# Forward pass of a transformer stack with attention, mixer and feed-forward layers

A Trainium2 kernel in Tile, and a series of changes to it. Each change is traced through the code, then its result is given.

The kernel keeps the 512 by 1024 activations `x` on chip and, for its matmuls, splits operands into a high and a low `F32R` part, multiplied in three passes into eight PSUM banks. `Weights` streams the weight blocks in one fixed order: `load` issues DMAs on `nc.sync`, whose order is the written order under `tc.manual_schedule(engines={SP})`, `_split` makes the pairs five units ahead of use, and `done` frees a unit and calls `fill`. Three `raw` slots hold loaded blocks, and `lent` sends some blocks to borrowed buffers: place 1 to one spare tile, place 2 to two `y` tiles and `gb[:, 1]`. `Blocks` computes feed-forward column pairs with a seven-product scheme whose scratch `z` and `u` alternate between `gb[:, 0]` with `gb[:, 1, :512]` and a further tile with `gb[:, 1, 512:]`. Semaphores are generated from the accesses in code order, and a pool slot is handed on once all accesses to its tile are over.

## The inputs

The reference program's inputs, by name, type and shape:

~~~text
x: float32 [1, 512, 1024]
a_w_qkv: float32 [1, 1024, 3072]
a_lambda: float32 [1, 4, 64]
a_subln_g: float32 [1, 128]
a_w_o: float32 [1, 1024, 1024]
kv_w: float32 [1024, 2048]
b_w_q: float32 [1, 1024, 1024]
b_rel_bias: float32 [1, 16, 513]
b_w_o: float32 [1, 1024, 1024]
ln_g: float32 [2, 2, 1024]
ln_b: float32 [2, 2, 1024]
ffn_w_in: float32 [2, 1024, 5632]
ffn_w_out: float32 [2, 2816, 1024]
pre_mix_g_2: float32 [1, 1024]
w_in_2: float32 [1, 1024, 2576]
gmlp_ln_g_2: float32 [1, 512]
gmlp_ln_b_2: float32 [1, 512]
gmlp_ws_2: float32 [1, 4, 128, 128]
gmlp_bs_2: float32 [1, 4, 128]
gmlp_out_g_2: float32 [1, 512]
gla_gate_w_2: float32 [1, 16, 256]
gla_gate_b_2: float32 [1, 256]
gla_out_g_2: float32 [1, 512]
w_out_2: float32 [1, 1024, 1024]
post_mix_g_2: float32 [1, 1024]
pre_ff_g_2: float32 [1, 1024]
w_ff1_2: float32 [1, 1024, 4096]
w_ff2_2: float32 [1, 4096, 1024]
post_ff_g_2: float32 [1, 1024]
~~~

## The kernel

This version passes the check below. Parts that the changes do not touch are left out, as marked.

~~~python
import math
from contextlib import ExitStack
import numpy as np
import concourse.bass as bass
import concourse.tile as tile
from concourse import mybir
from concourse._compat import with_exitstack
F32 = mybir.dt.float32
F32R = mybir.dt.float32r
AF = mybir.ActivationFunctionType
OP = mybir.AluOpType
AX = mybir.AxisListType
PE, SP = mybir.EngineType.PE, mybir.EngineType.SP
PSUM = bass.MemoryType.PSUM
S, D = 512, 1024
NT = S // 128
KT = D // 128
FF, FF2 = 2816, 4096
ALPHA = 4 ** 0.25
LAMBDA_INIT = 0.8 - 0.6 * math.exp(-0.3 * 0)
NEG = float(np.finfo(np.float32).min)
EPS_LN, EPS_2 = 1e-5, 1e-6
A_ORDER = (0, 8, 1, 2, 3, 9, 4, 5, 10, 6, 7, 11)
B_ORDER = A_ORDER
A_RATE, B_RATE = (3.6, 28, 2.0), (2.0, 54, 1.25)
A_PRIO, B_PRIO = None, 40
DELAY = 3
BB = 2
WO2, AT = (4, 4, 0, 0), ((0, 4), (0, 4), (0, 2))
TAIL, SPARE = (6, 7), ((11, 12), (10, 11, 12, 14))
TWO, LENT2 = 12, {"a": (0, 1, 0, 1), "b": (0, 1, 0, 1)}
FAST, FAST1 = range(4, 22), range(4, 14)
def _rope():
    inv = np.float32(10000.0) ** (-np.arange(0, 64, 2, dtype=np.float32) / np.float32(64))
    ang = inv[:, None].astype(np.float32) * np.arange(S, dtype=np.float32)[None, :]
    c, s = np.cos(ang).astype(np.float32), np.sin(ang).astype(np.float32)
    return np.concatenate([c, c, c, c]), np.concatenate([-s, s, -s, s])
class Weights:
    def __init__(self, nc, raw, pairs, specs, units, lent, n_raw, n_pairs):
        self.nc, self.raw, self.pairs, self.specs, self.units, self.lent = nc, raw, pairs, specs, units, lent
        self.room, self.n_pairs, self.lender = [n_raw, 1, 3], n_pairs, [None, None]
        self.loaded, self.split, self.released = 0, 0, 0
        self.r, self.p, self.extra, self.added = {}, {}, set(), set()
    def load(self, parts=0):
        i = self.loaded
        src, (a, b), n, c = self.specs[i]
        place = self.lent.get(i, 0)
        t = self.lender[place - 1]() if place else self.raw.tile([128, 1024], F32, name="wraw")
        v = t[:, c:c + a * b].rearrange("p (a b) -> p a b", a=a)
        if n is not None:
            self.nc.gpsimd.memset(t[:, :a * b], 0.0)
            v = v[:, :, :n]
        self.r[i] = t
        self.loaded += 1
        self.room[place] -= 1
        if parts:
            part = lambda a, m: a[:, m * a.shape[1] // parts:(m + 1) * a.shape[1] // parts]
            return lambda m: self.nc.sync.dma_start(part(v, m), part(src, m))
        self.nc.sync.dma_start(v, src)
    def _used(self, i):
        self.room[self.lent.get(i, 0)] += 1
        return self.r.pop(i)
    def _source(self, i, part):
# ... lines 64 to 94 left out
        def more():
            tt(a11, a22, a11, op=OP.subtract)
            tt(a12, a12, a11, op=OP.subtract)
        return self._used(i)[:, :], more
    def _split(self, pool, steps=1, name=None):
# ... lines 100 to 102 left out
        if name:
            both = pool.tile([128, 2048], F32, name=name).bitcast(F32R)
            hi, lo = both[:, :1024], both[:, 1024:]
        else:
            hi = pool.tile([128, 1024], F32R, name="whi")
            lo = pool.tile([128, 1024], F32R, name="wlo")
        n = a * b // steps
        def step(steps):
            for s in steps:
                sl = slice(s * n, (s + 1) * n)
# ... lines 113 to 125 left out
    def _loads(self):
        while self.loaded < len(self.specs) and self.room[self.lent.get(self.loaded, 0)]:
            self.load()
    def ahead(self, pool, n, name=None):
        for _ in range(n):
            self.extra.add(self.split)
            self._split(pool, name=name)
        self._loads()
    def fill(self, steps=0):
        if steps:
            return self._split(self.pairs, steps)
        while self.split < min(self.released + self.n_pairs + len(self.extra), len(self.units)):
            self._split(self.pairs)
        self._loads()
    def get(self, i):
        return self.p[i]
    def done(self, i):
        del self.p[i]
        assert i == self.released, (i, self.released)
        self.extra.discard(i)
        self.released += 1
        self.fill()
@with_exitstack
def body(ctx, tc, ins, out, stop=None, dbg=None):
    nc = tc.nc
    ts = lambda i: slice(i * 128, (i + 1) * 128)
    def bcast(src, n):
        return bass.AP(tensor=src.tensor, offset=src.offset, ap=[[0, 128], [1, n]])
    def cols(w, r0, nk, c0, n):
        ld = w.shape[-1]
        return bass.AP(tensor=w.tensor, offset=w.offset + r0 * ld + c0, ap=[[ld, 128], [128 * ld, nk], [1, n]])
    specs, units, lent, at = [], [], {}, {}
    def spec(key, w, r0, nk, c0, n, pad=None, unit=True):
        if unit:
            at[key] = len(units)
            units.append((len(specs), None))
        specs.append((cols(w, r0, nk, c0, n), (nk, pad or n), n if pad else None, 0))
    def spec_pair(key, w, c0, c1, fast):
        if fast:
            for part in range(4):
                at[key, part] = len(units)
                units.append((len(specs), part))
        for m, c in ((1, c1), (0, c0)) if fast else ((0, c0), (1, c1)):
            if fast and key[-1] >= 7 and len(specs) % 4 == 0:
                lent[len(specs)] = 1
            spec((key, "one", m), w, 0, 8, c, 128, unit=not fast)
    def rows(key, w, n):
        for k in range(n):
            spec((key, k), w, 128 * k, 1, 0, D)
    wqkv = ins["a_w_qkv"]
    for n in A_ORDER:
        if n < 8:
            for w in (0, 1) if n == 0 else (1, 0):
                spec(("aq" if w == 0 else "ak", n), wqkv, 0, 8, 1024 * w + 128 * n, 128)
        else:
            for s in range(2):
                spec(("av", n - 8, s), wqkv, 512 * s, 4, 2048 + 256 * (n - 8), 256)
    rows("awo", ins["a_w_o"], 8)
    def ffn_specs(l):
        w = ins["ffn_w_in"][l]
        for f in range(22):
            spec_pair(("f", l, f), w, 128 * f, FF + 128 * f, f in FAST)
        rows(("fo", l), ins["ffn_w_out"][l], 22)
    ffn_specs(0)
# ... lines 190 to 209 left out
    for f in range(16):
        spec_pair(("f1", f), ins["w_ff1_2"], 256 * f, 256 * f + 128, f in FAST1)
    w, added = ins["w_ff2_2"], set()
    def spec_two(key, q, kind, transfer):
        for n in range(2):
            at[key, kind, q, n] = len(units)
            if n in transfer:
                added.add(len(units))
            units.append((len(specs), kind + str(n)))
        for odd in (0, 1) if kind == "a" else (1, 0):
            c = 512 if kind == "a" and odd else 0
            if LENT2[kind][(2 * q + odd) % 4] and (kind == "b" or q > 1):
                lent[len(specs)] = 2
            specs.append((cols(w, 256 * q + 128 * odd, 1, c, 1024 - c), (1, 1024 - c), None, c))
    for q in range(TWO):
        spec_two("f2", q, "a", (0, 1) if q % 2 else (0,))
    second = []
    for q in range(TWO):
        second.append(("b", q))
        spec_two("f2", q, "b", (0,))
        if q % 3 == 2 and 2 * TWO + 2 * (q // 3) + 2 <= 28:
            for k in range(2 * TWO + 2 * (q // 3), 2 * TWO + 2 * (q // 3) + 2):
                second.append(("one", k))
                spec(("f2", k), w, 128 * k, 1, 0, D)
    tail_f2 = [k for k in range(2 * TWO, 32) if ("one", k) not in second]
    for k in tail_f2:
        spec(("f2", k), w, 128 * k, 1, 0, D)
    const = ctx.enter_context(tc.tile_pool(name="const", bufs=1))
    raw = ctx.enter_context(tc.tile_pool(name="raw", bufs=3))
    pairs = ctx.enter_context(tc.tile_pool(name="pairs", bufs=5))
    small = ctx.enter_context(tc.tile_pool(name="small", bufs=4))
    psum = ctx.enter_context(tc.tile_pool(name="psum", bufs=8, space=PSUM))
    dram = ctx.enter_context(tc.tile_pool(name="dram", bufs=1, space=bass.MemoryType.DRAM))
    ctx.enter_context(tc.manual_schedule(engines={SP}))
    ones = const.tile([128, 1], F32, name="ones")
    mhalf = const.tile([128, 8], F32, name="mhalf")
    x = [const.tile([128, D], F32, name=f"x{t}") for t in range(NT)]
    xh = const.tile([128, KT, S], F32R, name="xh")
    xl = const.tile([128, KT, S], F32R, name="xl")
    W = Weights(nc, raw, pairs, specs, units, lent, 3, 5)
    W.added = added
    def load_x(t):
        nc.sync.dma_start(x[t], ins["x"][0, ts(t), :])
    def half_x(t, c):
        sl = slice(512 * c, 512 * c + 512)
        nc.sync.dma_start(x[t][:, sl], ins["x"][0, ts(t), sl])
    half_x(0, 0)
    half_x(0, 1)
    first = W.load(2)
    first(0)
    half_x(1, 0)
    half_x(1, 1)
    first(1)
    W.load()
    load_x(2)
    load_x(3)
    W.load()
    ident = const.tile([128, 128], F32, name="ident")
    nc.gpsimd.memset(ident, 1.0)
    nc.gpsimd.affine_select(ident, ident, pattern=[[-1, 128]], compare_op=OP.is_equal, fill=0.0, base=0,
                            channel_multiplier=1)
    nc.vector.memset(ones, 1.0)
    nc.vector.memset(mhalf, -0.5)
    gb = const.tile([128, 2, D], F32, name="gb")
    def rsqrt(r, v, scale, eps):
        n = v.shape[-1]
        u = small.tile([128, 8], F32, name="rs_in")
        nc.vector.tensor_scalar(u[:, :n], v, scale, eps, op0=OP.mult, op1=OP.add)
        nc.gpsimd.tensor_tensor(r, u[:, :n], mhalf[:, :n], op=OP.pow)
    def passes(ps, lhs, rhs, first, last, lsel, rsel):
        for n, (a, b) in enumerate(((0, 0), (0, 1), (1, 0))):
            nc.tensor.matmul(ps, lhs[a][lsel], rhs[b][rsel], start=first and n == 0, stop=last and n == 2)
    def bank(*shape):
        return psum.tile([128, *(shape or (512,))], F32, name="ps")
    def load_gb(g, b=None):
        nc.sync.dma_start(gb[:, 0], bcast(g, D))
        if b is not None:
            nc.sync.dma_start(gb[:, 1], bcast(b, D))
    def transposed(t, y=None):
        y = x[t] if y is None else y
        for c in range(2):
            p = bank(4, 128)
            for k in range(4):
                nc.tensor.transpose(p[:, k, :], y[:, ts(4 * c + k)], ident)
            hi, lo = (w[:, 4 * c:4 * c + 4, ts(t)] for w in (xh, xl))
            nc.scalar.activation(hi, p, AF.Copy)
            nc.vector.tensor_tensor(lo, p, hi.bitcast(F32), op=OP.subtract)
    def layer_norm(t, banks):
        st = small.tile([128, 8], F32, name="ln_st")
        for c in range(2):
            y = x[t][:, c * 512:(c + 1) * 512]
            nc.vector.scalar_tensor_tensor(y, y, ALPHA, banks[c], op0=OP.mult, op1=OP.add, accum_out=st[:, c:c + 1])
        nc.vector.tensor_scalar(st[:, 2:3], st[:, 0:1], st[:, 1:2], -1.0 / D, op0=OP.add, op1=OP.mult)
        for c in range(2):
            y = x[t][:, c * 512:(c + 1) * 512]
            nc.scalar.activation(banks[c], y, AF.Square, bias=st[:, 2:3], accum_out=st[:, 3 + c:4 + c])
        for c in range(2):
            sl = slice(c * 512, (c + 1) * 512)
            y = x[t][:, sl]
            nc.vector.scalar_tensor_tensor(y, y, st[:, 2:3], gb[:, 0, sl], op0=OP.add, op1=OP.mult)
        nc.vector.tensor_scalar(st[:, 5:6], st[:, 3:4], st[:, 4:5], 1.0 / D, op0=OP.add, op1=OP.mult)
        rsqrt(st[:, 6:7], st[:, 5:6], 1.0, EPS_LN)
        for c in range(2):
            sl = slice(c * 512, (c + 1) * 512)
            y = x[t][:, sl]
            nc.vector.scalar_tensor_tensor(y, y, st[:, 6:7], gb[:, 1, sl], op0=OP.mult, op1=OP.add)
    todo = {}
    def later(slot, f, *a):
        todo.setdefault(slot, []).append((f, a))
    def run_slots(stream=(), rate=(0, 0, 0), prio=None):
        stream, spent, quota = list(stream), 0.0, 0.0
        for slot in range(max(todo) + 1):
            quota += rate[0] if slot < rate[1] else rate[2]
            units = []
            while stream and spent < quota:
                cost, f = stream.pop(0)
                spent += cost
# ... lines 327 to 338 left out
    class Out:
        def __init__(self, key, order, operand):
            self.key, self.order, self.operand = key, list(order), operand
            self.banks, self.act, self.ran = {}, {}, set()
        def __call__(self, k, t, halves=(0, 1)):
            if t not in self.banks:
                self.banks[t] = [bank(), bank()]
            if k not in self.act:
                self.act[k] = self.operand(k)
            w = W.get(at[self.key, k])
            act = self.act[k]
            first, last = k == self.order[0], k == self.order[-1]
            for n, (a, b) in enumerate(((0, 0), (0, 1), (1, 0))):
                for c in halves:
                    nc.tensor.matmul(self.banks[t][c], act[a][:, ts(t)], w[b][:, 0, c * 512:(c + 1) * 512],
                                     start=first and n == 0, stop=last and n == 2,
                                     skip_group_check=self.order[0] < 0)
        def done(self, k):
            W.done(at[self.key, k])
    def out_phase(o, finish, after, tail, spare=None, last=None):
        head = [k for k in o.order[:-tail] if k >= 0 and k not in o.ran]
        for n, k in enumerate(head):
            if spare and n in spare[0]:
                spare[1]()
            for t in range(NT):
                o(k, t)
            o.done(k)
        for t in range(NT):
            if last and t == NT - 1:
                return last(o, o.order[-tail:])
            for n, k in enumerate(o.order[-tail:]):
                o(k, t)
                if t == NT - 1:
                    o.done(k)
                if t >= 2 and n == tail // 2 - 1:
                    after(t - 2)
            finish(t, o.banks[t])
    def two_parts(o, key, n_two, second, view, slots, tmp, z5):
# ... lines 377 to 381 left out
        def split(b, name, v):
            hi, lo = slots(b, name)
            nc.scalar.activation(hi, v, AF.Copy)
            tt(lo, v, hi.bitcast(F32), op=OP.subtract)
            parts[b, name] = hi, lo
        def blocks(b):
            v = view(b)
            return [v[:, :, tile, half] for half in range(2) for tile in range(2)]
        def first(b):
            (a11, a12, a21, a22), (s1, s2) = blocks(b), tmp
            tt(s1, a21, a22, op=OP.add)
# ... lines 393 to 398 left out
            tt(a11, a12, s2, op=OP.subtract)
        def then(b):
            a11, a12, a21, a22 = blocks(b)
            split(b, "A12", a12)
            split(b, "S4", a11)
            split(b, "A22", a22)
        def product(unit, half, q, name, t0, c, begin):
            w, act = W.get(at[unit]), parts[q // 2, name]
            for m in range(2):
                for n, (i, j) in enumerate(((0, 0), (0, 1), (1, 0))):
                    nc.tensor.matmul(o.banks[t0 + m][c], act[i][:, q % 2, ts(m)], w[j][:, 4 * half:4 * half + 4],
                                     start=begin and n == 0, stop=False, skip_group_check=True)
# ... lines 411 to 434 left out
        for kind, q in second:
            if kind == "one":
# ... lines 437 to 439 left out
                continue
            if q % 2 == 0 and q + 2 < n_two:
                then(q // 2 + 1)
            product((key, "b", q, 0), 0, q, "A12", 0, 0, False)
            product((key, "b", q, 0), 1, q, "S4", 0, 1, False)
            W.done(at[key, "b", q, 0])
            product((key, "b", q, 1), 0, q, "A22", 2, 0, False)
            W.done(at[key, "b", q, 1])
    def out_units(o):
        ks = [(t, k) for t in range(2) for k in range(5)] + [(t, k) for k in (5, 6) for t in range(2)]
        return [(1.3, lambda k=k, t=t: o(k, t)) for t, k in ks]
# ... lines 451 to 459 left out
            if n == at0:
                after(0)
            if n == at1:
                after(1)
        finish(3, o.banks[3])
    def in_tiles(keys, evac, lead=0, tails=(), fast=None, side={}):
        def run(key, p, a, b):
            w = W.get(at[key])
            for k in range(KT):
                passes(p[:, a:b], w, (xh, xl), k == 0, k == KT - 1, (slice(None), k), (slice(None), k, slice(a, b)))
        early = [bank() for _ in keys[:lead]]
        for n, key in enumerate(keys[:lead]):
            run(key, early[n], 0, 256)
            if n < len(tails):
                for f in tails[n]:
                    f()
        n = 0
        for key in keys:
            if key[-1] == "pair":
                fast(n, key[0])
                n += 1
            else:
                p = early[n] if n < lead else bank()
                run(key, p, 256 if n < lead else 0, 512)
                W.done(at[key])
                evac(n, p)
            for f in side.get(n, ()):
                f()
            n += 1
    def pair_keys(key, fast):
        return [(key, "pair")] if fast else [(key, "one", m) for m in range(2)]
    class Blocks:
        def __init__(self, f, th, tl, z):
            self.f, self.t, self.n, self.z = f, (th, tl), 0, z
        def steps(self):
            tt = nc.vector.tensor_tensor
            f, half = self.f, (slice(0, 256), slice(256, 512))
            (b11, b12), (b21, b22) = ([f[j][:, :, h] for h in half] for j in range(2))
            def whole(j, h):
                sl = (slice(None), slice(4 * j, 4 * j + 4), half[h])
                tt(f[j][:, :, half[h]], xh[sl].bitcast(F32), xl[sl].bitcast(F32), op=OP.add)
            def parts(j, h):
                hi, lo = (t[:, j, :, half[h]] for t in self.t)
                v = f[j][:, :, half[h]]
                nc.scalar.activation(hi, v, AF.Copy)
                tt(lo, v, hi.bitcast(F32), op=OP.subtract)
            sub = lambda d, a, b: (lambda: tt(d, a, b, op=OP.subtract))
            return [lambda: whole(0, 0), lambda: whole(0, 1), sub(b11, b12, b11), lambda: whole(1, 1),
                    lambda: parts(0, 0), sub(b12, b22, b12), lambda: whole(1, 0), sub(b22, b22, b11),
                    lambda: parts(0, 1), sub(b21, b21, b22), lambda: parts(1, 0), lambda: parts(1, 1)]
        def __call__(self, key, after_t=None):
            a, b, c, d = (bank(2, 256) for _ in range(4))
            quarter = lambda t: t.rearrange("p (a b) -> p a b", b=256)
            if not self.n:
                self.z = [(quarter(gb[:, 0]), quarter(gb[:, 1, :512])), (quarter(self.z()), quarter(gb[:, 1, 512:]))]
            z, u = self.z[self.n % 2]
            self.n += 1
            def product(part, h, dst, src, j, right):
                w = W.get(at[key, part])
                for k in range(4):
                    sel = (slice(None), 4 * j + k) if src[0] is xh else (slice(None), j, k)
                    passes(dst, w, src, k == 0, k == 3, (slice(None), 4 * h + k),
                           (*sel, slice(256 * right, 256 * right + 256)))
            X, T, tt = (xh, xl), self.t, nc.vector.tensor_tensor
            product(0, 0, c[:, 1], T, 1, 0)
            W.done(at[key, 0])
            product(1, 0, d[:, 0], X, 0, 0)
            nc.scalar.activation(z[:, 1], d[:, 0], AF.Copy)
            product(1, 1, a[:, 0], X, 1, 0)
            W.done(at[key, 1])
            product(2, 0, b[:, 1], T, 0, 1)
            product(2, 1, b[:, 0], T, 0, 0)
            if after_t:
                after_t()
            W.done(at[key, 2])
            product(3, 0, a[:, 1], T, 1, 1)
            tt(z[:, 0:4:3], a, z[:, 1:2].to_broadcast([128, 2, 256]), op=OP.add)
            tt(u, b, z[:, 3:4].to_broadcast([128, 2, 256]), op=OP.add)
            tt(z[:, 3], b[:, 0], u[:, 1], op=OP.add)
            product(3, 1, c[:, 0], X, 1, 1)
            W.done(at[key, 3])
            tt(z[:, 1:3], c, u, op=OP.add)
            return z
# ... lines 543 to 551 left out
    def part_values(name, g, t, s, p):
        w = W.get(at[name, g, s])
        for k in range(4 * s, 4 * s + 4):
            passes(p, (xh, xl), w, k == 0, k == KT - 1, (slice(None), k, ts(t)), (slice(None), k % 4))
        if t == NT - 1:
            W.done(at[name, g, s])
# ... lines 558 to 565 left out
    def stacked(pool, qk, j, which, p, hi, lo, scale=0.125, moved=True):
        if j not in qk:
            both = pool.tile([128, 4 * S], F32, name="qk").bitcast(F32R)
            qk[j] = [both[:, n * S:n * S + S] for n in range(4)]
            kl = pool.tile([128, 2 * S], F32, name="kl").bitcast(F32R)
# ... lines 571 to 589 left out
    def stacked_scores(p, part, m, i, N):
        yield lambda: nc.tensor.matmul(p[:, :N], part[m][:, ts(i)], part[2 + m][:, :N], start=True, stop=False)
        yield lambda: nc.tensor.matmul(p[:, :N], part[m][:, ts(i)], part[4 + m][:, :N], start=False, stop=True)
    def attention_a(es, oT, wo):
        pool = lambda name, bufs, **kw: es.enter_context(tc.tile_pool(name=name, bufs=bufs, **kw))
        persist, work = pool("a_const", 1), pool("a_work", 2)
        cs = persist.tile([128, 2, S], F32, name="cs")
        lp = persist.tile([128, 4, 64], F32, name="lp")
        cols_a = persist.tile([128, 128], F32, name="cols_a")
        gcol, lam = cols_a[:, 0:1], cols_a[:, 4:8]
        aT = tuple(persist.tile([128, 4, S], F32R, name=f"aT{q}") for q in "hl")
        def load_constants():
            nc.sync.dma_start(cs[:, 0], ins["rope_cos"])
            nc.sync.dma_start(cs[:, 1], ins["rope_sin"])
            nc.sync.dma_start(lp.rearrange("p a b -> p (a b)"), bcast(ins["a_lambda"], 256))
            nc.sync.dma_start(gcol, bass.AP(tensor=ins["a_subln_g"].tensor, offset=ins["a_subln_g"].offset,
                                            ap=[[1, 128], [1, 1]]))
# ... lines 607 to 617 left out
        def tick(n):
            for e in late:
                e[0] -= n
            while late and late[0][0] <= 0:
                _, f, a = late.pop(0)
                f(*a)
# ... lines 624 to 632 left out
        def rope_split(h, which, r):
            stacked(work, qk, h, which, r, x[3][:, which * S:which * S + S], r, moved=h > 0)
        def project(h, which, part):
            tick(1)
            p = part_project(("aq" if which == 0 else "ak", h), state, part)
            if p is not None:
                rope(h, which, p)
        def values(g, t, c):
            tick(1)
            if t == 0 and c == 0:
                v = work.tile([128, 4 * S], F32, name="v").bitcast(F32R).rearrange("p (q t e) -> p q t e", q=2, t=NT)
# ... lines 644 to 653 left out
        def scores(h, i, place):
            n = 128 * (i + 1)
            N = max(256, n)
            st = small.tile([128, 8], F32, name="a_st")
            e = x[(4 * h + place) % 3].rearrange("p (m k) -> p m k", m=2)
            ps = [bank(), bank()]
            if h not in sums:
                sums[h] = small.tile([128, NT], F32, name="a_s0")
# ... lines 662 to 685 left out
        def values_product(h):
# ... lines 687 to 692 left out
            o = work.tile([128, S], F32, name="a_o")
# ... lines 694 to 697 left out
        def norm_sums(h):
            p = bank()
            for i in range(NT):
                nc.tensor.matmul(p[:, i:i + 1], o_[h][1][:, ts(i)], ones, start=True, stop=True)
            r = small.tile([128, 4], F32, name="a_r")
            nc.vector.scalar_tensor_tensor(r, sums[h], EPS_LN, sums[h], op0=OP.mult, op1=OP.mult)
# ... lines 704 to 706 left out
        def norm_apply(h):
            p, o = bank(), o_[h][0]
            for i in range(NT):
                nc.tensor.transpose(p[:, ts(i)], ss[h][:, i:i + 1].to_broadcast([128, 128]), ident)
            nc.vector.scalar_tensor_tensor(o, p, gcol, o, op0=OP.mult, op1=OP.mult)
            hi, lo = (w[:, h] for w in oT)
            nc.scalar.activation(hi, o, AF.Copy)
            nc.vector.tensor_tensor(lo, o, hi.bitcast(F32), op=OP.subtract)
        with tc.manual_schedule():
            transposed(0)
            second = W.fill(4)
            transposed(1)
            second()
            load_constants()
            W.fill(1)()
            in_tiles([("aq", 0), ("ak", 0)], lambda n, p: later(n, rope, 0, n, p), 2,
                     [[lambda: transposed(2)], [lambda: transposed(3)]])
            constants()
# ... lines 725 to 730 left out
        for h in range(8):
            for n, i in enumerate((3, 2, 1, 0)):
                later(4 * h + n, scores, h, i, n)
                if n == 0 and h:
                    later(4 * h + 2, values_product, h - 1)
                later(4 * h + n + 2, transposes, h, i)
# ... lines 737 to 743 left out
    def splitter(buffers, src):
        def operand(k):
            hi, lo = buffers(k)
            nc.scalar.activation(hi, src[k], AF.Copy)
            nc.vector.tensor_tensor(lo, src[k], hi.bitcast(F32), op=OP.subtract)
            return hi, lo
        return operand
    def side_steps(steps, n, each):
        side = {}
        for i, f in enumerate(steps):
            side.setdefault(n + i // each, []).append(f)
        return side
    def ffn(l, tails, finish, after):
        with tc.tile_pool(name="h", bufs=6) as hp:
            four = [hp.tile([128, 4 * S], F32, name="h4") for _ in range(6)]
            h = [t[:, n * S:n * S + S] for t in four for n in range(4)]
            with tc.tile_pool(name="blocks", bufs=1) as bp:
                tiles = [bp.tile([128, PAD + 8 * S], F32R, name=n)[:, PAD:] for n, PAD in (("th", 112), ("tl", 0))]
                th, tl = (t.rearrange("p (j k s) -> p j k s", j=2, k=4) for t in tiles)
                blocks = Blocks([t.rearrange("p (k s) -> p k s", k=4) for t in four[4:6]], th, tl,
                                lambda: four[5][:, 2 * S:])
                room = bp.tile([128, 2 * S], F32, name="room")
                W.lender[0] = lambda: room
                def evac(n, p):
                    f = n // 2
                    if n % 2 == 0:
                        nc.scalar.activation(h[f], p, AF.Silu)
                    else:
                        nc.vector.tensor_tensor(h[f], p, h[f], op=OP.mult)
                o = Out(("fo", l), range(22), splitter(lambda k: [t[:, k % 7 * S + 16:k % 7 * S + S + 16] for t in tiles], h))
                def first_parts():
                    for k in range(2):
                        o.act[k] = o.operand(k)
                def fast(n, key):
                    z = blocks(key, first_parts if n == 42 else None)
                    nc.scalar.activation(z[:, 0:2], z[:, 0:2], AF.Silu)
                    nc.vector.tensor_tensor(h[n // 2].rearrange("p (a b) -> p a b", a=2), z[:, 2:4], z[:, 0:2], op=OP.mult)
                keys = [k for f in range(22) for k in pair_keys(("f", l, f), f in FAST)]
                in_tiles(keys, evac, 4, tails, fast, side_steps(blocks.steps(), 0, 2))
                load_gb(ins["ln_g"][l, 1], ins["ln_b"][l, 1])
                out_phase(o, finish, after, TAIL[l], (SPARE[l], lambda: W.ahead(hp, 1, "h4")))
    copies = dram.tile([16, 128, 640], F32, name="copies")
    def bias_rows():
        ext, edge = gb[0:16, 0, :385], gb[0:16, 1, :255]
        extd = dram.tile([16, 640], F32, name="extd")
        tab = ins["b_rel_bias"]
        nc.gpsimd.dma_start(ext, bass.AP(tensor=tab.tensor, offset=tab.offset, ap=[[513, 16], [1, 385]]))
        nc.vector.tensor_scalar(ext, ext, -1.0, None, op0=OP.mult)
        nc.vector.tensor_copy(edge, ext[:, 0:1].to_broadcast([16, 255]))
        nc.gpsimd.dma_start(extd[:, 255:640], ext)
        nc.gpsimd.dma_start(extd[:, 0:255], edge)
        for hd in range(16):
            nc.gpsimd.dma_start(copies[hd], bass.AP(tensor=extd.tensor, offset=extd.offset + 640 * hd,
                                                    ap=[[0, 128], [1, 640]]))
    def attention_b(es, oT, wo, tails):
        pool = lambda name, bufs, **kw: es.enter_context(tc.tile_pool(name=name, bufs=bufs, **kw))
        persist, work = pool("b_const", 1), pool("b_work", 2)
        aT = tuple(persist.tile([128, 4, S], F32R, name=f"aT{q}") for q in "hl")
# ... lines 802 to 804 left out
        low = persist.tile([128, S], F32, name="low")
        def load_bias(hd):
            t = work.tile([128, S], F32, name="bias", bufs=BB)
            nc.gpsimd.dma_start(t, bass.AP(tensor=copies.tensor, offset=copies.offset + 128 * 640 * hd + 127,
                                           ap=[[639, 128], [1, S]]))
            nc.gpsimd.memset(t[0:64, 448:512], -NEG)
            bias[hd] = t
        def split(j, which, p):
            stacked(work, qk, j, which, p, gb[:, 0, S:], low, -0.125, moved=j > 0)
        def project(j, which, part):
            p = part_project(("bq" if which == 0 else "bk", j), state, part)
            if p is not None:
                split(j, which, p)
        def values(g, t, c):
            if t == 0 and c == 0:
                V[g] = work.tile([128, 4 * S], F32, name="v").bitcast(F32R).rearrange("p (t h q e) -> p t h q e", t=NT, h=4, q=2)
# ... lines 821 to 830 left out
        def scores(hd, i):
            j, m = hd // 2, hd % 2
            n = 128 * (i + 1)
            N = max(256, n)
            st = small.tile([128, 4], F32, name="b_st")
            e = gb[:, 1, S * i:S * i + S] if i < 2 else work.tile([128, S], F32, name="b_e")
# ... lines 837 to 892 left out
    def rms(dst, src, g, eps):
        st = small.tile([128, 8], F32, name="ln_st")
        nc.scalar.activation(dst, src, AF.Square, accum_out=st[:, 0:1])
        rsqrt(st[:, 1:2], st[:, 0:1], 1.0 / D, eps)
        nc.vector.scalar_tensor_tensor(dst, src, st[:, 1:2], g, op0=OP.mult, op1=OP.mult)
    def add_rms(t, banks, g, m):
        st = small.tile([128, 8], F32, name="ln_st")
# ... lines 900 to 907 left out
    def mixers(mb, tails):
        wt = es2.enter_context(tc.tile_pool(name="m_const", bufs=1))
        load = lambda t, src, n: nc.gpsimd.dma_start(t, bcast(src, n))
        glng, glnb, goutg, boutg = (wt.tile([128, 512], F32, name=n) for n in ("glng", "glnb", "goutg", "boutg"))
        cols_m = wt.tile([128, 128], F32, name="cols_m")
        bs, gbias = cols_m[:, 0:4], cols_m[:, 4:6]
        dec = cols_m[:, 8:24].rearrange("p (f c) -> p f c", f=2)
        wT = tuple(wt.tile([128, 4, 128], F32R, name=f"wT{q}") for q in "hl")
        mask = wt.tile([128, 128], mybir.dt.uint32, name="mask")
        gw = wt.tile([16, 256], F32, name="gw")
# ... lines 918 to 922 left out
        gp = g_es.enter_context(tc.tile_pool(name="gla", bufs=1))
        gw2 = g_es.enter_context(tc.tile_pool(name="gla_w", bufs=2))
        qe, ke, kd = (gp.tile([128, 2, S], F32, name=n) for n in ("qe", "ke", "kd"))
        vb = gp.tile([128, NT, 512], F32, name="vb")
        kdT = gp.tile([128, NT, 256], F32, name="kdT")
        zlrT = gp.tile([16, S], F32, name="zlrT")
        def evac(n, p):
            if n < 2:
                nc.scalar.activation(qe[:, n], p, AF.Copy, scale=0.125)
            elif n < 4:
                nc.scalar.activation(ke[:, n - 2], p, AF.Copy)
            else:
                nc.scalar.activation(zlrT, p[0:16], AF.Copy)
# ... lines 936 to 942 left out
        fm = gw2.tile([128, 128], F32, name="fm", bufs=1)
# ... lines 944 to 948 left out
        acc = {}
        def group(n, s, evac):
            if s == 0:
                acc[n] = [bank() for _ in range(NT)]
# ... lines 953 to 960 left out
        def evac_vb(t, p):
            nc.scalar.activation(vb[:, t], p, AF.Copy)
        group("zvb", 0, evac_vb)
        gate_es = ExitStack()
        tp = gate_es.enter_context(tc.tile_pool(name="gate", bufs=1))
        def gates():
            reset = tp.tile([128, 512], F32, name="reset")
            nc.vector.memset(reset, 1.0)
            nc.vector.memset(reset.rearrange("p (c k) -> p c k", k=64)[:, :, 0:1], 0.0)
            A, B, C, E, F = (tp.tile([128, 2, S], F32, name=f"gt{n}") for n in "ABCEF")
# ... lines 971 to 992 left out
        gp2 = g_es.enter_context(tc.tile_pool(name="gla2", bufs=1))
        sT = [gp2.tile([128, 2, 2, 128], F32, name=f"sT{t}") for t in range(NT)]
        states = gp2.tile([128, 8, 2, 128], F32, name="states")
        G = gp2.tile([128, NT, 512], F32, name="G")
        for t in range(NT):
            nc.vector.memset(sT[t], 0.0)
        def scores(t):
            for m in range(2):
                p = bank(2, 128)
                sl = slice(64 * m, 64 * m + 64)
                for f in range(2):
                    nc.tensor.matmul(p[:, f], ke[sl, f, ts(t)], qe[sl, f, ts(t)], start=True, stop=True)
                nc.vector.copy_predicated(sT[t][:, m], mask[:, None, :].to_broadcast([128, 2, 128]), p)
        def keys(t2):
            p = bank(2, 2, 128)
            for a in range(2):
                for f in range(2):
                    nc.tensor.transpose(p[:, a, f], kd[:, f, ts(2 * t2 + a)], ident)
            nc.scalar.activation(kdT[:, 2 * t2:2 * t2 + 2], p.rearrange("p a f k -> p a (f k)"), AF.Copy)
# ... lines 1012 to 1028 left out
        def outputs(t):
            b = gw2.tile([128, 2, 2, 128], F32, name="bt")
            st = small.tile([128, 8], F32, name="g_st")
# ... lines 1032 to 1049 left out
        def mix_transposed(t, src, dst, k0):
            p = bank(4, 128)
            for k in range(4):
                nc.tensor.transpose(p[:, k], src[:, ts(k)], ident)
            hi, lo = (w[:, k0:k0 + 4, ts(t)] for w in dst)
            nc.scalar.activation(hi, p, AF.Copy)
            nc.vector.tensor_tensor(lo, p, hi.bitcast(F32), op=OP.subtract)
        def evac_g(t, p):
            nc.scalar.activation(G[:, t], p, AF.Silu)
            nc.vector.tensor_tensor(G[:, t], G[:, t], boutg, op=OP.mult)
        M = {}
        def open_gmlp():
            g_es.close()
            mp = es2.enter_context(tc.tile_pool(name="gmlp", bufs=1))
            M["w"] = es2.enter_context(tc.tile_pool(name="gmlp_w", bufs=2))
            for n in ("u", "mx"):
                M[n] = mp.tile([128, NT, 512], F32, name="gm_" + n)
            M["v"] = tuple(mp.tile([128, NT * 512], F32, name=f"gm_v{q}").bitcast(F32R)
                           .rearrange("p (t e) -> p t e", t=NT) for q in "hl")
            M["pairs"] = es2.enter_context(tc.tile_pool(name="pairs_w", bufs=1))
            M["pool"] = mp
        def spatial_weights():
            ws = M["w"].tile([128, 4, 128], F32, name="ws", bufs=1)
# ... lines 1073 to 1080 left out
        def evac_v(t, p):
            v = M["w"].tile([128, 512], F32, name="gv")
            st = small.tile([128, 6], F32, name="gv_st")
            mv = small.tile([128, 8], F32, name="ln_st")
# ... lines 1085 to 1093 left out
        def spatial(h):
            p = bank(4, 128)
            passes(p, wT, M["v"], True, True, (slice(None), h), (slice(None), slice(None), ts(h)))
            nc.scalar.activation(M["mx"][:, :, ts(h)], p, AF.Identity, bias=bs[:, h:h + 1])
        gm = {}
        def evac_u(t, p):
# ... lines 1100 to 1102 left out
            st = small.tile([128, 8], F32, name="ln_st")
# ... lines 1104 to 1128 left out
        def operand(k):
            return tuple(w[:, k - 4] for w in mb) if k >= 4 else (xh[:, k], xl[:, k])
# ... lines 1131 to 1138 left out
    def dump():
        for t in range(NT):
            nc.sync.dma_start(out[0, ts(t), :], x[t])
    def mixer_layer(l, attention, key, *a):
        with tc.tile_pool(name="oT", bufs=1) as op:
            oT = tuple(op.tile([128, 8, S], F32R, name=f"oT{q}") for q in "hl")
# ... lines 1145 to 1152 left out
    T = transposed
# ... lines 1154 to 1164 left out
    yp = ctx.enter_context(tc.tile_pool(name="y", bufs=2))
    es2 = ctx.enter_context(ExitStack())
    g3 = es2.enter_context(tc.tile_pool(name="g3", bufs=1)).tile([128, D], F32, name="g3")
    def finish_f1(t, banks):
        layer_norm(t, banks)
        ys[t] = yp.tile([128, D], F32, name="y")
        rms(ys[t], x[t], g3, EPS_2)
# ... lines 1172 to 1177 left out
    mb = tuple(es2.enter_context(tc.tile_pool(name="mb" + q, bufs=1)).tile([128, 4, S], F32R, name="mb" + q)
# ... lines 1179 to 1181 left out
    def finish_mix(t, banks):
        ys[t] = yp.tile([128, D], F32, name="y")
        add_rms(t, banks, gb[:, 0], ys[t])
        rms(ys[t], x[t], gb[:, 1], EPS_2)
# ... lines 1186 to 1191 left out
    hp = es3.enter_context(tc.tile_pool(name="h2", bufs=1))
    h = hp.tile([128, 28, S], F32, name="h2")
    parts = [h, None]
    at_h = lambda n, m=1: parts[n // 28][:, n % 28:n % 28 + m]
    def evac_f1(n, p):
        t = at_h(n)[:, 0]
        nc.scalar.activation(t, p, AF.Relu)
        nc.vector.tensor_tensor(t, t, t, op=OP.mult)
    def fast_f1(n, key):
        z, to = blocks(key), at_h(n, 2).rearrange("p n (a b) -> p (n a) b", a=2)
        nc.scalar.activation(to, z[:, 0:4], AF.Relu)
        nc.scalar.activation(to, to, AF.Square)
    f1 = lambda a, b: [k for f in range(a, b) for k in pair_keys(("f1", f), f in FAST1)]
    with tc.tile_pool(name="blocks2", bufs=1) as bp:
        th, tl = (bp.tile([128, PAD + 8 * S], F32R, name=n)[:, PAD:].rearrange("p (j k s) -> p j k s", j=2, k=4)
                  for n, PAD in (("th2", 112), ("tl2", 0)))
        room = []
        def lender():
            if not room:
                room.append(yp.tile([128, D], F32, name="y"))
            return room[0]
        lend2 = []
        def lender_f2():
            n = len(lend2)
            lend2.append(yp.tile([128, D], F32, name="y") if n < 2 else gb[:, 1] if n == 2 else lend2[n - 3])
            return lend2[n]
        W.lender = [lender, lender_f2]
        blocks = Blocks([h[:, 14:18], h[:, 18:22]], th, tl, lambda: yp.tile([128, D], F32, name="y"))
        in_tiles(f1(0, 14), evac_f1, 5,
                 [[], [lambda: after_mix(2)], [], [], [lambda: after_mix(3)]], fast_f1, side_steps(blocks.steps(), 0, 2))
    hp3 = es3.enter_context(tc.tile_pool(name="h3", bufs=1))
    parts[1] = hp3.tile([128, 4, S], F32, name="h3")
    in_tiles(f1(14, 16), lambda n, p: evac_f1(n + 28, p))
    hs = es3.enter_context(tc.tile_pool(name="hs2", bufs=4))
    tmp, z5 = (hp3.tile([128, 2, 512], F32, name=n) for n in ("sums", "z5"))
    nc.sync.dma_start(gb[:, 0], bcast(ins["post_ff_g_2"], D))
    def finish_ff(t, banks):
        add_rms(t, banks, gb[:, 0], yp.tile([128, D], F32, name="y"))
        nc.scalar.dma_start(out[0, ts(t), :], x[t])
    def last_tile(o, ks):
        t, st = NT - 1, small.tile([128, 8], F32, name="ln_st")
        y, sq = (yp.tile([128, D], F32, name="y") for _ in range(2))
# ... lines 1234 to 1245 left out
        for c, queue in enumerate((nc.sync, nc.scalar)):
            nc.vector.scalar_tensor_tensor(x[t][:, half[c]], y[:, half[c]], st[:, 3:4], x[t][:, half[c]],
                                           op0=OP.mult, op1=OP.add)
            queue.dma_start(out[0, ts(t), half[c]], x[t][:, half[c]])
        for k in ks:
            o.done(k)
    o = Out("f2", [*(k for kind, k in second if kind == "one"), *tail_f2],
            splitter(lambda k: [hs.tile([128, S], F32R, name="s" + n) for n in "hl"], [at_h(k)[:, 0] for k in range(32)]))
    halves = lambda t: t.rearrange("p (q s) -> p q s", q=2)
    turn = []
    def slots(b, name):
        if b == 0 and name in ("A11", "S1", "S2", "S3"):
            return [halves(hs.tile([128, S], F32R, name="s" + n)) for n in "hl"]
        turn.append(name)
        return [halves(t[:, len(turn) % 8]) for t in (xh, xl)]
# ... lines 1261 to 1264 left out
_INS = ["x", "a_w_qkv", "a_lambda", "a_subln_g", "a_w_o", "kv_w", "b_w_q", "b_rel_bias", "b_w_o", "ln_g", "ln_b",
# ... lines 1266 to 1268 left out
def kernel(**inputs):
# ... lines 1270 to 1275 left out
    ins = {n: nc.dram_tensor("in_" + n, a.shape, mybir.dt.from_np(a.dtype), kind="ExternalInput").ap()
           for n, a in arrays.items()}
    out = nc.dram_tensor("out_0", (1, S, D), F32, kind="ExternalOutput").ap()
# ... lines 1279 to 1283 left out
~~~

## The check

Each version is built for the chip and then run in the instruction-level simulator with its race detector on. The run must end, and the outputs must be finite and agree with the reference within bounds. A version can fail by a data race (a PSUM bank conflict among them), a semaphore race, a deadlock, NaN or inf, wrong values, a read of memory that it has not written, or a refusal by the build. The simulator fills memory that was never written with NaN and refuses most reads of bytes that still belong to an earlier tile. Tile gives a tile its slot at its first write; tiles of one tag take their slots in the order in which the code first writes them, while other ready work may be reordered; a deadlock over slots is found when the kernel is built.

## Change 1, to the kernel above

~~~diff
--- before.py
+++ after.py
@@ -28,8 +28,9 @@
 BB = 2
 WO2, AT = (4, 4, 0, 0), ((0, 4), (0, 4), (0, 2))
 TAIL, SPARE = (6, 7), ((11, 12), (10, 11, 12, 14))
+WARM = (11, 4)
 TWO, LENT2 = 12, {"a": (0, 1, 0, 1), "b": (0, 1, 0, 1)}
-FAST, FAST1 = range(4, 22), range(4, 14)
+FAST, FAST1 = range(3, 22), range(3, 14)
 def _rope():
     inv = np.float32(10000.0) ** (-np.arange(0, 64, 2, dtype=np.float32) / np.float32(64))
     ang = inv[:, None].astype(np.float32) * np.arange(S, dtype=np.float32)[None, :]
@@ -218,7 +219,7 @@
             units.append((len(specs), kind + str(n)))
         for odd in (0, 1) if kind == "a" else (1, 0):
             c = 512 if kind == "a" and odd else 0
-            if LENT2[kind][(2 * q + odd) % 4] and (kind == "b" or q > 1):
+            if LENT2[kind][(2 * q + odd) % 4]:
                 lent[len(specs)] = 2
             specs.append((cols(w, 256 * q + 128 * odd, 1, c, 1024 - c), (1, 1024 - c), None, c))
     for q in range(TWO):
@@ -285,6 +286,7 @@
         nc.sync.dma_start(gb[:, 0], bcast(g, D))
         if b is not None:
             nc.sync.dma_start(gb[:, 1], bcast(b, D))
+    sums_of = []
     def transposed(t, y=None):
         y = x[t] if y is None else y
         for c in range(2):
@@ -294,6 +296,8 @@
             hi, lo = (w[:, 4 * c:4 * c + 4, ts(t)] for w in (xh, xl))
             nc.scalar.activation(hi, p, AF.Copy)
             nc.vector.tensor_tensor(lo, p, hi.bitcast(F32), op=OP.subtract)
+            if sums_of:
+                nc.scalar.activation(sums_of[0][c][:, :, ts(t)], p, AF.Copy)
     def layer_norm(t, banks):
         st = small.tile([128, 8], F32, name="ln_st")
         for c in range(2):
@@ -463,16 +467,16 @@
                 after(1)
         finish(3, o.banks[3])
     def in_tiles(keys, evac, lead=0, tails=(), fast=None, side={}):
-        def run(key, p, a, b):
+        def run(key, p, a, b, tail=()):
             w = W.get(at[key])
             for k in range(KT):
+                if k == KT - 2:
+                    for f in tail:
+                        f()
                 passes(p[:, a:b], w, (xh, xl), k == 0, k == KT - 1, (slice(None), k), (slice(None), k, slice(a, b)))
         early = [bank() for _ in keys[:lead]]
         for n, key in enumerate(keys[:lead]):
-            run(key, early[n], 0, 256)
-            if n < len(tails):
-                for f in tails[n]:
-                    f()
+            run(key, early[n], 0, 256, tails[n] if n < len(tails) else ())
         n = 0
         for key in keys:
             if key[-1] == "pair":
@@ -504,9 +508,10 @@
                 nc.scalar.activation(hi, v, AF.Copy)
                 tt(lo, v, hi.bitcast(F32), op=OP.subtract)
             sub = lambda d, a, b: (lambda: tt(d, a, b, op=OP.subtract))
-            return [lambda: whole(0, 0), lambda: whole(0, 1), sub(b11, b12, b11), lambda: whole(1, 1),
-                    lambda: parts(0, 0), sub(b12, b22, b12), lambda: whole(1, 0), sub(b22, b22, b11),
-                    lambda: parts(0, 1), sub(b21, b21, b22), lambda: parts(1, 0), lambda: parts(1, 1)]
+            sums_of[:] = [f]
+            return ([lambda: whole(0, 0), lambda: whole(1, 0)],
+                    [sub(b11, b12, b11), sub(b12, b22, b12), lambda: parts(0, 0), sub(b22, b22, b11),
+                     lambda: parts(0, 1), sub(b21, b21, b22), lambda: parts(1, 1), lambda: parts(1, 0)])
         def __call__(self, key, after_t=None):
             a, b, c, d = (bank(2, 256) for _ in range(4))
             quarter = lambda t: t.rearrange("p (a b) -> p a b", b=256)
@@ -713,7 +718,13 @@
             nc.scalar.activation(hi, o, AF.Copy)
             nc.vector.tensor_tensor(lo, o, hi.bitcast(F32), op=OP.subtract)
         with tc.manual_schedule():
+            warm = bank()
+            def warmed(n):
+                for _ in range(n):
+                    nc.tensor.matmul(warm[:, :128], ident, ident, start=True, stop=True)
+            warmed(WARM[0])
             transposed(0)
+            warmed(WARM[1])
             second = W.fill(4)
             transposed(1)
             second()
@@ -779,7 +790,10 @@
                     nc.scalar.activation(z[:, 0:2], z[:, 0:2], AF.Silu)
                     nc.vector.tensor_tensor(h[n // 2].rearrange("p (a b) -> p a b", a=2), z[:, 2:4], z[:, 0:2], op=OP.mult)
                 keys = [k for f in range(22) for k in pair_keys(("f", l, f), f in FAST)]
-                in_tiles(keys, evac, 4, tails, fast, side_steps(blocks.steps(), 0, 2))
+                first, then = blocks.steps()
+                tails = [[*tails[n], first[n]] if n < 2 else [*tails[n]] for n in range(4)]
+                tails[3].append(sums_of.clear)
+                in_tiles(keys, evac, 4, tails, fast, side_steps(then, 0, 2))
                 load_gb(ins["ln_g"][l, 1], ins["ln_b"][l, 1])
                 out_phase(o, finish, after, TAIL[l], (SPARE[l], lambda: W.ahead(hp, 1, "h4")))
     copies = dram.tile([16, 128, 640], F32, name="copies")
@@ -1217,8 +1231,9 @@
             return lend2[n]
         W.lender = [lender, lender_f2]
         blocks = Blocks([h[:, 14:18], h[:, 18:22]], th, tl, lambda: yp.tile([128, D], F32, name="y"))
-        in_tiles(f1(0, 14), evac_f1, 5,
-                 [[], [lambda: after_mix(2)], [], [], [lambda: after_mix(3)]], fast_f1, side_steps(blocks.steps(), 0, 2))
+        first, then = blocks.steps()
+        in_tiles(f1(0, 14), evac_f1, 5, [[first[0]], [lambda: after_mix(2)], [first[1]], [],
+                                         [lambda: after_mix(3), sums_of.clear]], fast_f1, side_steps(then, 0, 2))
     hp3 = es3.enter_context(tc.tile_pool(name="h3", bufs=1))
     parts[1] = hp3.tile([128, 4, S], F32, name="h3")
     in_tiles(f1(14, 16), lambda n, p: evac_f1(n + 28, p))
~~~

The change widens `FAST` and `FAST1`, copies transposed tiles straight into the `Blocks` buffers through `sums_of`, adds warm-up matmuls, moves the tails inside `run`, and lends tiles from `q` 0 on. Two things are to be checked: whether the early `lender_f2` load into `gb[:, 1]` avoids the columns the last `Blocks` call still writes as `u`, and whether `sums_of` fills both right halves before the first subtraction.

`FAST1 = range(3, 14)` makes eleven `Blocks` calls. Call 10, for `f` 13, is even: its scratch is `gb[:, 0]` and `u` in `gb[:, 1, :512]`. The `y` tile of `z` and `gb[:, 1, 512:]` end with call 9. Five units ahead, the first three `W.done` of call 10 split the last blocks of `f` 14 and 15; each loads an even block of `w_ff2_2` into `raw` and lends for an odd one. The second loan takes the slot of `z`, which waits only for `f` 12. The third has `c = 512`, so it fills columns 512 to 1023 of `gb[:, 1]`, apart from the 0 to 511 that call 10 writes.

`blocks.steps()` sets `sums_of` before `in_tiles`. A copy goes to `sums_of[0][c][:, :, ts(t)]`, so tiles 2 and 3 fill columns 256 to 511 of both buffers. The tails hold `after_mix(2)` and `after_mix(3)`, the latter ahead of `sums_of.clear`; in `ffn` the clear closes `tails[3]`, the last lead. `whole(0, 0)` and `whole(1, 0)` fill the left halves during the leads. The subtractions are `side` work of the key loop, after every lead, and end at key 2, the last `parts` at key 3, before the first pair at key 6.

Verdict: it passes the check.

Result: the version passed the check.

## Change 2, on top of change 1

~~~diff
--- before.py
+++ after.py
@@ -39,7 +39,7 @@
 class Weights:
     def __init__(self, nc, raw, pairs, specs, units, lent, n_raw, n_pairs):
         self.nc, self.raw, self.pairs, self.specs, self.units, self.lent = nc, raw, pairs, specs, units, lent
-        self.room, self.n_pairs, self.lender = [n_raw, 1, 3], n_pairs, [None, None]
+        self.room, self.n_pairs, self.lender = [n_raw, 1, 2, 2, 3], n_pairs, [None] * 4
         self.loaded, self.split, self.released = 0, 0, 0
         self.r, self.p, self.extra, self.added = {}, {}, set(), set()
     def load(self, parts=0):
@@ -173,6 +173,18 @@
     def rows(key, w, n):
         for k in range(n):
             spec((key, k), w, 128 * k, 1, 0, D)
+    added = set()
+    def spec_two(key, w, q, kind, transfer, group):
+        for n in range(2):
+            at[key, kind, q, n] = len(units)
+            if n in transfer:
+                added.add(len(units))
+            units.append((len(specs), kind + str(n)))
+        for odd in (0, 1) if kind == "a" else (1, 0):
+            c = 512 if kind == "a" and odd else 0
+            if odd and (kind == "b" or q > 1):
+                lent[len(specs)] = group
+            specs.append((cols(w, 256 * q + 128 * odd, 1, c, 1024 - c), (1, 1024 - c), None, c))
     wqkv = ins["a_w_qkv"]
     for n in A_ORDER:
         if n < 8:
~~~

The change extends `room` to five entries and `lender` to four, lowering the third room count to 2, and adds an earlier `spec_two` taking `w` and `group`. Two things are to be checked: whether every `f2` spec is loaded before `_split` reads it when `room[2]` is 2, and whether each `spec_two` call meets a definition with its parameters and a `lent` place whose lender is set.

Places in `lent` are 1 and 2, so only `room[2]` matters. Each `q` puts its even row block in `raw` and lends for its odd one; its two units are the only ones built on them, so both places are back once the second is split. During `f` 13 the first two `W.done` load `q` 0 and `q` 1, filling both loans, and the third loads the even block of `q` 2. Splitting `q` 0 lets `_loads` take the odd block of `q` 2 and the even block of `q` 3. Two loans thus cover `q` and `q + 1`. In the "b" part, `q` 3 is complete once `q` 2 is split, with the single blocks 24 and 25 still between. `lender_f2` rotates three buffers under two loans, so a reused buffer has been split.

The new `spec_two` is bound before `wqkv`. Below `w, added = ins["w_ff2_2"], set()` stands `def spec_two(key, q, kind, transfer)`, which rebinds the name before the loops over `TWO` call it with four arguments. It writes place 2, and `W.lender = [lender, lender_f2]` is set before `f` 13 loads any such block.

Verdict: it passes the check.

Result: the version passed the check.

## Change 3, to the kernel above

~~~diff
--- before.py
+++ after.py
@@ -28,7 +28,7 @@
 BB = 2
 WO2, AT = (4, 4, 0, 0), ((0, 4), (0, 4), (0, 2))
 TAIL, SPARE = (6, 7), ((11, 12), (10, 11, 12, 14))
-TWO, LENT2 = 12, {"a": (0, 1, 0, 1), "b": (0, 1, 0, 1)}
+TWO, LENT2 = 12, {"a": (1, 0, 1, 0), "b": (1, 0, 1, 0)}
 FAST, FAST1 = range(4, 22), range(4, 14)
 def _rope():
     inv = np.float32(10000.0) ** (-np.arange(0, 64, 2, dtype=np.float32) / np.float32(64))
@@ -218,7 +218,7 @@
             units.append((len(specs), kind + str(n)))
         for odd in (0, 1) if kind == "a" else (1, 0):
             c = 512 if kind == "a" and odd else 0
-            if LENT2[kind][(2 * q + odd) % 4] and (kind == "b" or q > 1):
+            if LENT2[kind][(2 * q + odd) % 4]:
                 lent[len(specs)] = 2
             specs.append((cols(w, 256 * q + 128 * odd, 1, c, 1024 - c), (1, 1024 - c), None, c))
     for q in range(TWO):
~~~

The change lends tiles to the even row blocks of `w_ff2_2` instead of the odd ones, and does so from `q` 0 on. Two things are to be checked: whether the load that `lender_f2` places in `gb[:, 1]` is issued after the last `Blocks` call writes `u` there, and whether the first two `y` tiles of `lend2` get slots without a circular wait on `room` and `z`.

Ten `Blocks` calls run, so call 9, for `f` 13, writes `u` in `gb[:, 1, 512:]`. Splitting runs five units ahead. The last `W.done` of `f` 12 splits the first block of `f` 14, loads the last of `f` 15 and lends for `q` 0. `W.done(at[key, 0])` of `f` 13 loads the odd block of `q` 0 and lends for `q` 1. `W.done(at[key, 1])` lends for `q` 2: the third loan, 1024 columns wide, into `gb[:, 1]`. All this precedes `tt(u, b, ...)`, which must wait for that DMA.

Pool `y` has two slots. The first loan takes the one that `room` has left; the `y` tile of `z` holds the other until `fast_f1` for `f` 13 reads it. The second loan's DMA waits for that slot, and `tc.manual_schedule(engines={SP})` keeps the written order, so the `gb[:, 1]` DMA stands behind it on SP. `z` needs `u`, `u` needs the `gb[:, 1]` DMA, that needs the second loan, and this needs `z`.

`u` would also overwrite half of the lent block, but the circle stops the build first.

Verdict: it deadlocks.

Result: the version deadlocked.

~~~text
DeadlockException: Deadlock detected!
Tile y_15357 (needed by I-15358, InstDMACopy from kernel.py::59) is waiting for a slot of tag 'y' (without tag= or offset=, a tile's tag is its name) of pool 'y' (bufs=2); all of that tag's slots are held by y_14266, y_15330.
Tile sh_16292 (needed by I-16294, InstActivation from kernel.py::747) is waiting for a slot of tag 'sh' (without tag= or offset=, a tile's tag is its name) of pool 'hs2' (bufs=4); all of that tag's slots are held by sh_15618, sh_15623, sh_15627, sh_15632.
Tile ps_15613 (needed by I-15674, InstMatmult from kernel.py::409) is waiting for a slot of tag 'ps' (without tag= or offset=, a tile's tag is its name) of pool 'psum' (bufs=8); all of that tag's slots are held by ps_15336, ps_15337, ps_15609, ps_15610, ps_15611, ps_15612, ps_15614, ps_15616.
[cut]
~~~

## Change 4, to the kernel above

~~~diff
--- before.py
+++ after.py
@@ -28,7 +28,7 @@
 BB = 2
 WO2, AT = (4, 4, 0, 0), ((0, 4), (0, 4), (0, 2))
 TAIL, SPARE = (6, 7), ((11, 12), (10, 11, 12, 14))
-TWO, LENT2 = 12, {"a": (0, 1, 0, 1), "b": (0, 1, 0, 1)}
+TWO, LENT2 = 12, {"a": (0, 0, 0, 1), "b": (0, 1, 0, 1)}
 FAST, FAST1 = range(4, 22), range(4, 14)
 def _rope():
     inv = np.float32(10000.0) ** (-np.arange(0, 64, 2, dtype=np.float32) / np.float32(64))
@@ -218,7 +218,7 @@
             units.append((len(specs), kind + str(n)))
         for odd in (0, 1) if kind == "a" else (1, 0):
             c = 512 if kind == "a" and odd else 0
-            if LENT2[kind][(2 * q + odd) % 4] and (kind == "b" or q > 1):
+            if LENT2[kind][(2 * q + odd) % 4]:
                 lent[len(specs)] = 2
             specs.append((cols(w, 256 * q + 128 * odd, 1, c, 1024 - c), (1, 1024 - c), None, c))
     for q in range(TWO):
~~~

The change lends a tile, in the "a" part, only to the odd row block of every second `q`, and drops the `q > 1` condition. Two things are to be checked: whether the three `raw` slots hold both row blocks of each even `q` before `_split` reads them, and whether the `y` tile lent for `q` 1 gets a slot while `room` and `z` of `Blocks` may be live.

Index `(2 * q + odd) % 4` is 3 only for odd row blocks of odd `q`, so each even `q` takes two `raw` slots. Splitting runs five units ahead: the first three `W.done` of `f` 13 split the last blocks of `f` 14 and 15 and load both blocks of `q` 0 and the even block of `q` 1. The fourth splits `a0` of `q` 0 with both blocks present. Once `a1` is split both slots have come back, and both blocks of `q` 2 are loaded beside the even block of `q` 1. `q` 2 is therefore complete before `q` 1 is split, and the pattern repeats every two `q`.

The loan for `q` 1 comes with the third `W.done` of `f` 13. `room` was last read no later than when the blocks of `f` 13 were split, during `f` 12, so its `y` slot can be taken while `z` holds the other. The second loan, for `q` 3, follows the split of `q` 1 at the end of `f` 15's first block, after `fast_f1` has read `z`. The third, into `gb[:, 1]`, follows `q` 3, long after call 9 wrote and read `u`. No load stands before an access it waits for.

Verdict: it passes the check.

Result: the version passed the check.

## Change 5, on top of change 4

~~~diff
--- before.py
+++ after.py
@@ -28,7 +28,7 @@
 BB = 2
 WO2, AT = (4, 4, 0, 0), ((0, 4), (0, 4), (0, 2))
 TAIL, SPARE = (6, 7), ((11, 12), (10, 11, 12, 14))
-TWO, LENT2 = 12, {"a": (0, 0, 0, 1), "b": (0, 1, 0, 1)}
+TWO, LENT2 = 12, {"a": (0, 0, 0, 0), "b": (0, 1, 0, 1)}
 FAST, FAST1 = range(4, 22), range(4, 14)
 def _rope():
     inv = np.float32(10000.0) ** (-np.arange(0, 64, 2, dtype=np.float32) / np.float32(64))
~~~

The change stops lending in the "a" part, so that all its row blocks load into `raw` and only the "b" part uses `lender_f2`. Two things are to be checked: whether three `raw` slots, refilled by `_loads` after each `_split`, have both row blocks of the next `q` loaded in time, and whether the first `lend2` tiles of the "b" part find `yp` slots and `gb[:, 1]` free.

All twenty-four "a" row blocks go to `raw`. The first three `W.done` of `f` 13 split the last blocks of `f` 14 and 15 and load both blocks of `q` 0 and the even block of `q` 1. The fourth splits `a0` of `q` 0. After `a1` both slots have come back, and `_loads` has taken the odd block of `q` 1 and the even block of `q` 2. From then on each `q` gives back two slots and receives first the odd block of `q + 1`, so the next `done` always splits a complete `q`.

The first loan is made when `a0` of `q` 10 is split: `raw` takes the odd block of `q` 11, then the odd "b" block of `q` 0 is lent; when `a1` is split, its even block goes to `raw`, and the odd block of `q` 1 is lent. Units are released in order, as `done` asserts, so the first loan is made when `a1` of `q` 7 is done, after `f` 15. `z` and `room` have had their last reads by then, and both `y` slots come free. The third loan, when `q` 11 is split, finds `u` in `gb[:, 1]` long read; the load of `post_ff_g_2` touches only `gb[:, 0]`.

Verdict: it passes the check.

Result: the version passed the check.

## Change 6, to the kernel above

~~~diff
--- before.py
+++ after.py
@@ -28,7 +28,7 @@
 BB = 2
 WO2, AT = (4, 4, 0, 0), ((0, 4), (0, 4), (0, 2))
 TAIL, SPARE = (6, 7), ((11, 12), (10, 11, 12, 14))
-TWO, LENT2 = 12, {"a": (0, 1, 0, 1), "b": (0, 1, 0, 1)}
+TWO, LENT2 = 12, {"a": (1, 0, 1, 0), "b": (1, 0, 1, 0)}
 FAST, FAST1 = range(4, 22), range(4, 14)
 def _rope():
     inv = np.float32(10000.0) ** (-np.arange(0, 64, 2, dtype=np.float32) / np.float32(64))
~~~

The change lends tiles to the even row blocks of `w_ff2_2` instead of the odd ones in both parts, keeping the "a" part's start at `q` 2. Two things are to be checked: whether the order in which `_used` returns even and odd blocks keeps `room` open for every load that `_split` needs, and whether the full-width load into `gb[:, 1]` follows the last `Blocks` use of `u`.

From `q` 2 on each `q` lends for its even block and keeps its odd block in `raw`: one loan and one slot per `q`. The first three `W.done` of `f` 13 load both blocks of `q` 0 and the even block of `q` 1 into `raw`. The two units of a `q` are the only ones built on its blocks, so whichever is returned first, both are back after the second. Splitting `q` 0 opens room for the odd block of `q` 1, the loan of `q` 2, its odd block and the loan of `q` 3. Three slots and three loans then run two `q` ahead. In "b" the odd block comes first; `q` 3 is complete once `q` 2 is split, with blocks 24 and 25 between. Loans return in `q` order, so `lend2[n - 3]` is free at reuse.

The third loan, `q` 4, follows the odd block of `q` 3, whose slot must come from `q` 1. Units of `q` 1 are split only after `W.done` of `f` 14's second block, so the 1024-column load into `gb[:, 1]` is written after call 9 has read `u`. With no such load ahead of `u`, the two `y` loans wait only for `room` and `z`, which finish without them.

Verdict: it passes the check.

Result: the version passed the check.
